# A change to a kernel

A Trainium2 kernel in raw Bass. Each change is traced through the code before it is run; then its result is given, and at the end why.

## The inputs

From the reference program:

~~~python
D_MODEL = 2048
BATCH = 1
SEQ = 256
DEPTH = 1
GRID_W = 64
CTX_LEN = 256
HEAD_DIM = 128
NA_HEADS = 8
RET_HEADS = 8
NA_WIDTH = NA_HEADS * HEAD_DIM
RET_WIDTH = RET_HEADS * HEAD_DIM
MIX_WIDTH = NA_WIDTH + RET_WIDTH
WIN_ROWS = 8
WIN_COLS = 16
RET_CHUNK = 128
ROPE_BASE = 10000.0
N_EXPERTS = 16
EXPERT_FF = 1024
CAPACITY_FACTOR = 2
N_MOD = 6
EPS = 1e-6
NEG_INF = -1e30
KV_COLS = 2 * NA_WIDTH + 2 * RET_WIDTH
IN_COLS = KV_COLS + NA_WIDTH + 2 * RET_WIDTH
LAT_SPLITS = (NA_WIDTH, 2 * NA_WIDTH, 2 * NA_WIDTH + RET_WIDTH, KV_COLS, KV_COLS + NA_WIDTH, KV_COLS + NA_WIDTH + RET_WIDTH)
CTX_KV_SPLITS = (NA_WIDTH, 2 * NA_WIDTH, 2 * NA_WIDTH + RET_WIDTH)
CTX_Q_SPLITS = (NA_WIDTH, NA_WIDTH + RET_WIDTH)
kernel_name = 'hybrid_natten_retention_ecmoe_dit_block'
_drawn_inputs = setup_inputs
def setup_inputs(seed: int = 0) -> dict:
    key = jax.random.key(seed)
    ks = jax.random.split(key, 24)
    f32 = jnp.float32
    def nrm(k, shape, scale):
        return jax.random.normal(k, shape, f32) * scale
    gamma0 = 1.0 - 2.0 ** (-5.0 - jnp.arange(RET_HEADS, dtype=f32))
    decay_logit = jnp.log(gamma0) - jnp.log1p(-gamma0)
    return {
        'x': nrm(ks[0], (BATCH, SEQ, D_MODEL), 1.0),
        'c': nrm(ks[1], (BATCH, D_MODEL), 1.0),
        'ctx': nrm(ks[2], (BATCH, CTX_LEN, D_MODEL), 1.0),
        'c_ctx': nrm(ks[3], (D_MODEL,), 1.0),
        'w_mod': nrm(ks[4], (DEPTH, D_MODEL, N_MOD * D_MODEL), 0.5 * D_MODEL ** -0.5),
        'b_mod': nrm(ks[5], (DEPTH, N_MOD * D_MODEL), 0.02),
        'norm_mix_w': 1.0 + nrm(ks[6], (DEPTH, D_MODEL), 0.02),
        'norm_ffn_w': 1.0 + nrm(ks[7], (DEPTH, D_MODEL), 0.02),
        'w_in': nrm(ks[8], (DEPTH, D_MODEL, IN_COLS), D_MODEL ** -0.5),
        'na_rpb': nrm(ks[9], (DEPTH, NA_HEADS, 2 * WIN_ROWS - 1, 2 * WIN_COLS - 1), 0.1),
        'ret_decay_fwd': decay_logit[None] + nrm(ks[10], (DEPTH, RET_HEADS), 0.1),
        'ret_decay_bwd': decay_logit[None] + nrm(ks[11], (DEPTH, RET_HEADS), 0.1),
        'ret_gn_w': 1.0 + nrm(ks[12], (DEPTH, RET_WIDTH), 0.02),
        'w_out': nrm(ks[13], (DEPTH, MIX_WIDTH, D_MODEL), MIX_WIDTH ** -0.5),
        'w_router': nrm(ks[14], (DEPTH, D_MODEL, N_EXPERTS), D_MODEL ** -0.5),
        'w_gate': nrm(ks[15], (DEPTH, N_EXPERTS, D_MODEL, EXPERT_FF), D_MODEL ** -0.5),
        'w_up': nrm(ks[16], (DEPTH, N_EXPERTS, D_MODEL, EXPERT_FF), D_MODEL ** -0.5),
        'w_down': nrm(ks[17], (DEPTH, N_EXPERTS, EXPERT_FF, D_MODEL), EXPERT_FF ** -0.5),
        'final_norm_w': 1.0 + nrm(ks[18], (D_MODEL,), 0.02),
    }
def setup_inputs(seed=0):
    import zlib
    import numpy as np
    out = dict(_drawn_inputs(seed))
    spreads = {}
    factors = {'b_mod': 3.121,
     'norm_mix_w': 8.0,
     'norm_ffn_w': 8.0,
     'na_rpb': 25.631,
     'ret_gn_w': 8.0,
     'final_norm_w': 8.061}
    for name, (base, spread) in spreads.items():
        noise = np.random.default_rng([zlib.crc32(name.encode()), seed]).standard_normal(out[name].shape)
        drawn = base * np.exp(spread * noise) if base else spread * noise
        out[name] = __import__('jax').numpy.asarray(drawn.astype(out[name].dtype))
    for name, factor in factors.items():
        out[name] = (out[name] * factor).astype(out[name].dtype)
    return out
~~~

## The kernel

This version passes the check below. Parts that the changes do not touch are left out, as marked.

~~~python
from contextlib import ExitStack
import concourse.bass as bass
import numpy as np
from concourse import mybir
F32 = mybir.dt.float32
F32R = mybir.dt.float32r
BF16 = mybir.dt.bfloat16
ALU = mybir.AluOpType
ACT = mybir.ActivationFunctionType
AX_X = mybir.AxisListType.X
P = 128
D = 2048
KC = D // P
SEQ = 256
# ... lines 15 to 25 left out
NB = len(BLOCKS)
NO = D // 512
MOD_BEFORE = 8
# ... lines 29 to 35 left out
MOD_SUMS = {((b, k + 1) if k + 1 < KC else (b + 1, 0)): i for (b, k), (i, c) in MOD_AT.items() if c == KC - 1 and i != ASIDE}
MOD_SUMS[6, KC - 1] = ASIDE
MOD_FINISH = {((b, k + 1) if k + 1 < KC else (b + 1, 0)): i for (b, k), i in MOD_SUMS.items()}
# ... lines 39 to 45 left out
def ffn_dims(k):
    return slice(P * k, P * k + P)
# ... lines 48 to 51 left out
def place(b, k):
    return 2 * k + b if b < PAIRED else CHUNKS * b + k
# ... lines 54 to 59 left out
def query_cols(b, t):
    return slice(SEQ * (t // 2), SEQ * (t // 2) + SEQ) if b == 1 else slice(0, SEQ)
# ... lines 62 to 67 left out
def stream_items():
    items = []
    for i in range(MOD_BEFORE):
        for q in range(4):
            items.append(("mod", i, q))
            if q == 3 and i % 2 == 0:
                items += [("w", b, i // 2) for b in range(PAIRED)]
    for b in range(PAIRED, NB + NO):
        for q in range(4):
            items.append(("w", b, q))
            for k in range(4 * q, 4 * q + 4):
                if (b, k) in MOD_AT and MOD_AT[b, k][1] % 2 == 0:
                    i, c = MOD_AT[b, k]
                    items.append(("mod", i, c // 2))
    return items
def busy_until(item):
# ... lines 84 to 86 left out
    if kind == "mod":
        b, k = MOD_STEPS[KC * (b - MOD_BEFORE) + 2 * q + 1]
        return place(b, k)
    return place(b, 4 * q + 3) - AHEAD
# ... lines 91 to 125 left out
def build(nc, x, x_cols, cond, w_mod_a, w_mod_b, b_row, w_in, rpb, w_out,
          w_gate, w_up, w_down, w_down_last, fw, k_decay, k_small, k_late, out):
# ... lines 128 to 200 left out
    modc = more("modc", [4, KC, 2])
    a2 = more("a2", [KC])
    ss = more("ss", [8])
    rs = more("rs", [8])
    mhalf = more("mhalf", [8])
    nmax = more("nmax", [4])
    psumm = more("psumm", [4])
    prec = more("prec", [4])
    mv = more("mv", [8, 2])
    rg = more("rg", [8])
    assert pos[0] * 1024 + 16512 <= 229368
    ident = small[:, 0:128]
    slots = small[:, 128:160]
    stack = small[:, 160:192]
    sel = small[:, 192:194]
    bcol = small[:, 194:258].rearrange("p (m k) -> p m k", m=4)
    nmc = small[:, 258:274]
    nfc = small[:, 274:290]
    gnc = small[:, 290:298]
    decs = small[:, 298:314]
    cosT = small[:, 314:570].rearrange("p (t d) -> p t d", t=2)
    sinT = small[:, 570:826].rearrange("p (t d) -> p t d", t=2)
    wr = small[:, 826:1082].rearrange("p (k e) -> p k e", k=KC)
    stat = at("stat", 172, [4, 512])
    rstd_b, diag = pb[:, 0, :], pb[:, 1, :]
    wrb = rt[:, 256:512].rearrange("p (k e) -> p k e", k=KC)
    shift_sum, shift_lg = rt[:, 212:228], rt[:, 228:244]
    aff = rt[:, 0:32].rearrange("p (t e) -> p t e", t=2)
    rmax, rsum = rt[:, 32:34], rt[:, 34:36]
    gts = rt[:, 36:68].rearrange("p (t e) -> p t e", t=2)
    sels = rt[:, 68:100].rearrange("p (t e) -> p t e", t=2)
    slotm = rt[:, 100:132].rearrange("p (t e) -> p t e", t=2)
    top8 = rt[:, 132:164]
    eq_b = rt[:, 164:180].bitcast(BF16).rearrange("p (t e) -> p t e", t=2)
    gt_b = rt[:, 180:196].bitcast(BF16).rearrange("p (t e) -> p t e", t=2)
    sel_b = rt[:, 196:212].bitcast(BF16).rearrange("p (t e) -> p t e", t=2)
    bank = [es.enter_context(nc.psum_tensor(f"bank{i}", [P, 512], F32)) for i in range(8)]
    def sem(name):
        return es.enter_context(nc.semaphore(name))
    consts_in = sem("consts_in")
    rows_in = sem("rows_in")
    cond_in = sem("cond_in")
    decay_in = sem("decay_in")
    late_in = sem("late_in")
    fw_in, fw_kept = sem("fw_in"), sem("fw_kept")
    extra_full = sem("extra_full")
    bias_in = sem("bias_in")
    tok_in = [sem(f"tok_in{t}") for t in range(4)]
    ring_full = [sem(f"ring_full{i}") for i in range(12)]
    spare_full = sem("spare_full")
    early_full = sem("early_full")
    half_full = [sem("half_full_a"), sem("half_full_b")]
    acc_zero = sem("acc_zero")
    h_in = sem("h_in")
    out_done = sem("out_done")
    act_link, dve_link, pool_link = sem("act_link"), sem("dve_link"), sem("pool_link")
    squares, folded, token_sq = sem("squares"), sem("folded"), sem("token_sq")
    mean_sq, rstd_ok, diag_ok, rstd_pe, normed = sem("mean_sq"), sem("rstd_ok"), sem("diag_ok"), sem("rstd_pe"), sem("normed")
    rstd_kept = sem("rstd_kept")
    pool_init, c_act = sem("pool_init"), sem("c_act")
    mod_item_used, part_act, part_dve = sem("mod_item_used"), sem("part_act"), sem("part_dve")
    mod_mac = sem("mod_mac")
    mod_small, mod_add, a_ready = sem("mod_small"), sem("mod_add"), sem("a_ready")
    lg_act, lg_dve = sem("lg_act"), sem("lg_dve")
    u_aff, uh_ok, ul_ok = sem("u_aff"), sem("uh_ok"), sem("ul_ok")
    hi_split, lo_split, chunk_used, tile_done = sem("hi_split"), sem("lo_split"), sem("chunk_used"), sem("tile_done")
    ev_act, ev_dve, roped = sem("ev_act"), sem("ev_dve"), sem("roped")
    kq_turned, kq_act, kq_dve = sem("kq_turned"), sem("kq_act"), sem("kq_dve")
    na_score, na_biased, na_exp, na_norm = sem("na_score"), sem("na_biased"), sem("na_exp"), sem("na_norm")
    na_turned, na_pt, na_out, na_mix = sem("na_turned"), sem("na_pt"), sem("na_out"), sem("na_mix")
    powers, masks = sem("powers"), sem("masks")
    ret_score, ret_masked, ret_out, ret_kept = sem("ret_score"), sem("ret_masked"), sem("ret_out"), sem("ret_kept")
    gate_act, ret_var, ret_rstd, ret_gated = sem("gate_act"), sem("ret_var"), sem("ret_rstd"), sem("ret_gated")
    ret_stats, ret_normed = sem("ret_stats"), sem("ret_normed")
    ret_turned, ret_mix_a, ret_mix_d = sem("ret_turned"), sem("ret_mix_a"), sem("ret_mix_d")
    mh_ok, ml_ok = sem("mh_ok"), sem("ml_ok")
    row_in = [sem(f"row_in{n}") for n in range(2)]
    m5_kept, h_ready, h_sq = sem("m5_kept"), sem("h_ready"), sem("h_sq")
    h_turned, ht_act, ht_dve = sem("h_turned"), sem("ht_act"), sem("ht_dve")
    shift_in, shift_pe = sem("shift_in"), sem("shift_pe")
# ... lines 281 to 287 stand in the diff
    f_pre, f_out_a = sem("f_pre"), sem("f_out_a")
    gate_sum = sem("gate_sum")
    f_sq_a, f_mean, f_rstd, f_out = sem("f_sq_a"), sem("f_mean"), sem("f_rstd"), sem("f_out")
    items = stream_items()
    n_items = len(items)
    item_at = {it: n for n, it in enumerate(items)}
    slot, fill, fills, free_at = [], [], [0] * 12, [-99] * 12
    for n, item in enumerate(items):
        kind, b, q = item
        usable = [0, 1, 2, 3]
        if n < item_at["w", PAIRED, 0]:
            usable += [4, 5]
        if n < item_at["w", 2, 2]:
            usable += [6, 10, 11]
        if n < item_at["w", 3, 0]:
            usable.append(7)
        s_ = min(usable, key=lambda i: free_at[i])
        free_at[s_] = busy_until(item)
# ... lines 306 to 311 stand in the diff
    n_even = [sum((tiles_of(i) + 1) // 2 for i in range(b)) for b in range(NB + 1)]
    def wait_evacuated(eng, b, t):
        if b >= NB:
            eng.wait_ge(h_ready, 2 * (b - NB) + t + 1)
        else:
            eng.wait_ge(ev_dve if t % 2 else ev_act, n_even[b] + t // 2 + 1)
    last_user = {}
    before = {}
    for b in range(NB + NO):
        for t in range(tiles_of(b)):
            before[b, t] = last_user.get(bank_of(b, t)) if b != 1 else None
            last_user[bank_of(b, t)] = (b, t)
    n_tile = [sum(tiles_of(i) - 1 for i in range(b)) for b in range(NB + NO + 1)]
    def wait_projected(eng, b, t):
        if t == tiles_of(b) - 1 or b == 1:
            eng.wait_ge(chunk_used, place(b, KC - 1) + 1)
        else:
            eng.wait_ge(tile_done, n_tile[b] + t + 1)
    kq_blocks = [b for b in range(NB) if BLOCKS[b][0] in ("kr", "qr")]
    n_kq = {b: sum(tiles_of(i) for i in kq_blocks if i < b) for b in kq_blocks}
    n_kk = {b: sum(tiles_of(i) for i in kq_blocks if i < b and BLOCKS[i][0][0] == "k") for b in kq_blocks}
    n_qq = {b: n_kq[b] - n_kk[b] for b in kq_blocks}
    ROPED = 2 * sum(1 for i in kq_blocks if BLOCKS[i][0][1] == "r")
    n_rope = {b: 2 * sum(1 for i in kq_blocks if i < b and BLOCKS[i][0][1] == "r") for b in kq_blocks}
    def wait_turned_read(eng, m):
        for b in kq_blocks:
            if n_kq[b] <= m < n_kq[b] + tiles_of(b):
                if BLOCKS[b][0][0] == "k":
                    eng.wait_ge(kq_dve, n_kk[b] + m - n_kq[b] + 1)
                else:
                    eng.wait_ge(kq_act, n_qq[b] + m - n_kq[b] + 1)
    moe_pairs = [2, 3] + sorted(range(2), key=lambda d: max(free_at[2 * d], free_at[2 * d + 1])) + [4, 5]
    RING = len(moe_pairs)
    def slot_buf(s):
        return ring[:, s, :] if s < 8 else (ring_b if s < 10 else ring_c)[:, s % 2, :]
    def ring_place(i):
        return i - (i > SPLIT) - (i > SPARE) - (i > EARLY) - (i > EXTRA)
    def moe_item(g, ei, i):
        first = isinstance(g, int) and g == ei == 0
        if first and i == EARLY:
            return early[:, :], early_full, 16
        if first and i == SPARE:
# ... lines 354 to 364 stand in the diff
        return both.rearrange("p s c -> p (s c)")
    last_bank = (bank[5], bank[7])
    def is_final(g, ei):
        return isinstance(g, int) and g == ei == 3
    def comb_bank(g, ei, cb, t):
        return (bank[cb] if t else bank[6]) if is_final(g, ei) else bank[6 + t]
    def combine_waits(g, ei):
        return ei < 3 and not (isinstance(g, int) and g == 3 and ei == 2)
    OUT_PIECES = ((1, 0, 512), (1, 512, 1280), (1, 1280, D), (0, 1024, D))
    def mod_acc(i):
        return (tmp[:, 0:2, :] if i == ASIDE else part[:, :, :]).rearrange("p a n -> p (a n)")
    x_v = x[0].rearrange("(t p) d -> t p d", p=P)
    out_v = out[0].rearrange("(t p) d -> t p d", p=P)
    block = es.enter_context(nc.Block())
    @block.sync
    def _(sp):
        def expert_item(e, i, at_):
            d = moe_pairs[at_ % RING]
            src = (w_gate, w_up, w_down)[i // 4][bass.ds(e, 1), i % 4]
            sp.dma_start(pair_buf(d), src.rearrange("a p n -> (a p) n")).then_inc(ring_full[2 * d], 16)
        def between(item):
            if item == ("w", NB + 1, 0):
                sp.wait_ge(chunk_used, CHUNKS * NB)
                sp.dma_start(early[:, :], w_down[0, EARLY - 8]).then_inc(early_full, 16)
            if item == ("w", NB + 1, 2):
                sp.wait_ge(ret_out, 8)
                sp.wait_ge(ret_gated, 2)
                expert_item(0, 0, ring_place(0))
            if item == ("w", NB + 2, 0):
                expert_item(0, 1, ring_place(1))
            if item == ("w", NB + 2, 2):
                sp.wait_ge(masks, 8)
                sp.wait_ge(ret_masked, 8)
                sp.dma_start(spare[:, 0:2048], w_up[0, SPARE - 4][:, 0:2048]).then_inc(spare_full, 16)
                sp.dma_start(extra_a[:, :, :].rearrange("p a n -> p (a n)"), w_down[0, EXTRA - 8][:, 0:2048]).then_inc(extra_full, 16)
                sp.wait_ge(roped, ROPED)
                sp.wait_ge(ret_mix_a, 4)
                sp.wait_ge(a_ready, MOD_BEFORE + 1)
                sp.dma_start(extra_b[:, :, :].rearrange("p a n -> p (a n)"), w_down[0, EXTRA - 8][:, 2048:3584]).then_inc(extra_full, 16)
        for j in range(4):
            sp.dma_start(xnT[:, 4 * j:4 * j + 4, :].rearrange("p k t -> p (k t)"), x_cols[j]).then_inc(tok_in[j], 16)
        def row_on_all(cb):
            sp.dma_start(part[:, cb % 2, :], mrow[32 * cb:32 * cb + 32, 0, :].unsqueeze(1).broadcast_to([32, 4, 512])).then_inc(row_in[cb % 2], 16)
        for n, (kind, b, q) in enumerate(items):
            if kind == "w" and (b, q) == (NB + 1, 1):
                sp.wait_ge(mod_small, MOD_BEFORE + 8)
                sp.wait_ge(mod_add, MOD_BEFORE + 8)
                row_on_all(0)
                row_on_all(1)
            if kind == "w" and (b, q) in ((NB + 2, 3), (NB + 3, 2)):
                sp.wait_ge(h_ready, 2 * (b - NB - 1))
                row_on_all(b - NB)
            if fill[n] > 16:
                k0, b0, q0 = items[max(i for i in range(n) if slot[i] == slot[n])]
                if k0 == "mod" and b0 < MOD_BEFORE:
                    sp.wait_ge(mod_item_used, 4 * b0 + q0 + 1)
                elif k0 == "mod":
                    sp.wait_ge(mod_mac, KC * (b0 - MOD_BEFORE) + 2 * q0 + 2)
                else:
                    sp.wait_ge(lo_split, place(b0, 4 * q0 + 3) + 1)
            if kind == "mod" and b < MOD_BEFORE:
                src = w_mod_a[b, q]
            elif kind == "mod":
                src = w_mod_b[b - MOD_BEFORE, q]
            else:
                src = w_in[b, q] if b < NB else w_out[b - NB, q]
            sp.dma_start(slot_buf(slot[n]), src).then_inc(ring_full[slot[n]], 16)
            between((kind, b, q))
        def last_down_item(j):
# ... lines 434 to 457 stand in the diff
            for n in range(18, 30):
                sp.wait_ge(moe_used, e * 12 + (n - RING + 1))
                if n in (20, 24, 28):
                    sp.sem_inc(down_begun, 1)
                expert_item(e + n // 12, n % 12, n - 4)
        for i in range(6, 8):
            sp.wait_ge(moe_used, 12 * (E - 1) + i - RING + 1)
            expert_item(E - 1, i, i - 4)
        for j in range(8):
            if j % 2 == 0:
                sp.wait_ge(moe_used, 12 * (E - 1) + 8 + j // 2 - RING + 1)
            last_down_item(j)
            if j == 1:
                sp.dma_start(mrow[0:P:32, 1, :], fw.rearrange("(q n) -> q n", q=4)).then_inc(fw_in, 16)
        for i, (t, c0, c1) in enumerate(OUT_PIECES):
            sp.wait_ge(f_out, i + 1)
            sp.dma_start(out_v[t][:, c0:c1], h2n[:, t, c0:c1]).then_inc(out_done, 16)
        sp.wait_ge(out_done, 16 * (len(OUT_PIECES) + 1))
    @block.tensor
    def _(pe):
        mm = nc.tensor.matmul
        def mod_item(i, q):
            if i >= 2 and q == 0:
                pe.wait_ge(mod_add, i - 1)
            wait_item(pe, ("mod", i, q))
            w = slot_buf(slot[item_at["mod", i, q]]).rearrange("p (k c) -> p k c", k=4)
            for quad in range(4):
                last = mm(bank[6 + i % 2][32 * quad:32 * quad + 32, :], csT[:, 4 * q + quad, :],
                          w[:, quad, :], start=q == 0, stop=q == 3)
            last.then_inc(mod_item_used, 1)
        def mod_sums(i):
            if i < MOD_BEFORE:
                if i == 0:
                    pe.wait_ge(consts_in, 16)
                pe.wait_ge(part_act, i + 1)
                for j in range(4):
                    last = mm(bank[6 + i % 2][:, 2 * j:2 * j + 2], part[:, i % 2, P * j:P * j + P], sel, start=True, stop=True)
            else:
                pe.wait_ge(mod_mac, KC * (i - MOD_BEFORE + 1))
                pe.wait_ge(mod_add, i)
                acc = mod_acc(i)
                for half in range(2):
                    if (i - 4) // 2 in (2, 5):
                        quad = 2 * (i % 2) + half
                        last = mm(bank[7][32 * quad:32 * quad + 32, :], ones[:, 0:32], acc[:, 512 * half:512 * half + 512], start=True, stop=True)
                    else:
                        for i2 in range(4 * half, 4 * half + 4):
                            last = mm(bank[7][:, 2 * i2:2 * i2 + 2], acc[:, ffn_dims(i2)], ones[:, 0:2], start=True, stop=True)
            last.then_inc(mod_small, 1)
        def project(b, k, tiles=None):
            cidx = place(b, k)
            if b == 0:
                pe.wait_ge(ul_ok, k + 1)
            if b == NB:
                pe.wait_ge(ml_ok, k + 1)
            pe.wait_ge(lo_split, cidx + 1)
            wh, wl = whl[:, cidx % (AHEAD + 1), 0, :], whl[:, cidx % (AHEAD + 1), 1, :]
            hi, lo = (uh, ul) if b < NB else (mh, ml)
            for t in range(tiles_of(b)) if tiles is None else tiles:
                if k == 0 and before[b, t]:
                    wait_evacuated(pe, *before[b, t])
                ps = bank[bank_of(b, t)][:, :]
                cols = slice(P * t, P * t + P)
                if is_direct(b):
                    n = SEQ if BLOCKS[b][0] == "qn" else 2 * SEQ
                    to = ps[:, query_cols(b, t)] if BLOCKS[b][0] == "qn" else ps
                    shared = b == 1
                    mm(to, wh[:, cols], hi[:, k, 0:n], start=k == 0 and not (shared and t >= 2), stop=False)
                    mm(to, wl[:, cols], hi[:, k, 0:n], start=False, stop=False)
                    last = mm(to, wh[:, cols], lo[:, k, 0:n], start=False, stop=k == KC - 1 and not (shared and t < 2))
                else:
                    mm(ps, hi[:, k, cols], wh, start=k == 0, stop=False)
                    mm(ps, hi[:, k, cols], wl, start=False, stop=False)
                    last = mm(ps, lo[:, k, cols], wh, start=False, stop=k == KC - 1)
                if t == tiles_of(b) - 1:
                    last.then_inc(chunk_used, 1)
                elif k == KC - 1:
                    last.then_inc(tile_done, 1)
        def turn_tile(b, i):
            m, t = n_kq[b] + i, turn_order(b)[i]
# ... lines 538 to 618 left out
        def keep_clock(n, b=3):
            for _ in range(n):
# ... lines 621 to 708 left out
                if prev in RET_BLOCKS and k == 8:
                    ret_turn(RET_BLOCKS[prev])
                if b > NB and k == 4:
                    turn_stream(b - NB - 1)
                if b == NB + 1 and k == 9:
                    pe.wait_ge(shift_in, 1)
                    pe.wait_ge(ht_act, 1)
                    mm(bank[6][:, 0:E], ones[:, :], shift_sum, start=True, stop=True).then_inc(shift_pe, 1)
        for j in range(NO - 1):
            router_chunks(j)
        turn_stream(NO - 1)
        router_chunks(NO - 1).then_inc(lg_pe, 1)
        pe.wait_ge(lg_copied, 1)
        for t in range(2):
            last = mm(bank[5][:, E * t:E * t + E], lpart[:, P * t:P * t + P], stack[:, 0:E], start=True, stop=True)
        last.then_inc(r_pe, 1)
        keep_clock(6)
        pe.wait_ge(r_dve, 2)
        for t in range(2):
            last = nc.tensor.transpose(bank[0][0:E, P * t:P * t + P], aff[:, t, :], ident)
        last.then_inc(r_pe, 1)
        keep_clock(19)
        pe.wait_ge(r_dve, 3)
        for i in range(2):
            for t in range(2):
                last = nc.tensor.transpose(bank[1][:, E * (2 * i + t):E * (2 * i + t) + E],
                                           affT[0:16, 1 + i, P * t:P * t + P], ident[0:16, 0:16])
        last.then_inc(r_pe, 1)
        pe.wait_ge(r_dve, 4)
        pe.wait_ge(late_in, 32)
        for t in range(2):
            srcs = [(ones_b, eq_b[:, 0, :])] * (t == 1) + [(tri_b, eq_b[:, t, :]), (ones_b, gt_b[:, 0, :]), (ones_b, gt_b[:, 1, :])]
            for i, (l, r) in enumerate(srcs):
                last = mm(bank[4][:, E * t:E * t + E], l[:, :], r, start=i == 0, stop=i == len(srcs) - 1)
        last.then_inc(r_pe, 1)
        keep_clock(3)
        pe.wait_ge(r_dve, 5)
        for t in range(2):
            srcs = [(ones_b, sel_b[:, 0, :])] * (t == 1) + [(tri_b, sel_b[:, t, :])]
            for i, (l, r) in enumerate(srcs):
                last = mm(bank[5][:, E * t:E * t + E], l[:, :], r, start=i == 0, stop=i == len(srcs) - 1)
        last.then_inc(r_pe, 1)
        keep_clock(4)
        def gather(g, j):
            for k in range(2 * j, 2 * j + 2):
                for t in range(2):
                    last = mm(bank[2 + j % 2][:, P * (k % 2):P * (k % 2) + P], h[:, t, ffn_dims(k)],
                              ohr[:, t, bass.ds(g * P, P)], start=t == 0, stop=t == 1)
            last.then_inc(gathered, 1)
        def combine(g, ei, cb, tiles=(0, 1)):
            pe.wait_ge(y_ok, g * 16 + (4 * ei + cb + 2))
            if is_final(g, ei):
                pe.wait_ge(comb_add, g * 32 + (8 * ei + max(2 * cb, 1)))
            for t in tiles:
                if not is_final(g, ei):
                    pe.wait_ge(comb_add, g * 32 + max(8 * ei + 2 * cb + t, 1))
                mm(comb_bank(g, ei, cb, t)[:, :], gcur[:, P * t:P * t + P], yy[:, cb, :],
                   start=True, stop=True).then_inc(comb, 1)
        pe.wait_ge(r_dve, 6)
        pe.sem_inc(summed, 1)
        pe.sem_inc(comb, 1)
        def down_rows(g, ei):
            for j in range(4):
                if isinstance(g, int) and g == ei == 0 and 8 + j == EXTRA:
                    pe.wait_ge(extra_full, 48)
                    pieces = extra
                else:
                    buf, full, count = moe_item(g, ei, 8 + j)
                    pe.wait_ge(full, count)
                    pieces = [buf[:, 512 * p:512 * p + 512] for p in range(8)]
                for r in (2 * j, 2 * j + 1):
                    for cb in range(4):
                        quad = (r + cb) % 4
                        last = mm(bank[cb][32 * quad:32 * quad + 32, :], hT[:, r, :], pieces[4 * (r % 2) + cb],
                                  start=r < 4, stop=r >= 4)
                last.then_inc(moe_used, 1)
            if not combine_waits(g, ei):
                for cb in range(4):
                    combine(g, ei, cb)
        def down_columns(g, ei):
# ... lines 789 to 795 stand in the diff
                              start=r == 0, stop=r == 1)
                last.then_inc(moe_used, 1)
                if j in (2, 4):
                    combine(g, ei, cb - 1)
                if j == 6:
                    combine(g, ei, 2, (0,))
            combine(g, ei, 2, (1,))
            pe.wait_ge(y_ok, g * 16 + (4 * ei + 5))
            for t in range(2):
                mm(last_bank[t][:, :], gcur[:, P * t:P * t + P], yy[:, 3, :], start=False, stop=True).then_inc(comb, 1)
        def spread_gates(g, ei):
            pe.wait_ge(g_ok, g * 4 + (ei + 1))
            mm(bank[5][:, 0:SEQ], spread[:, ei, :], tg[:, :], start=True, stop=True).then_inc(g_pe, 1)
        def sum_quads(first, end):
            for i in range(first, end):
                last = mm(bank[4][:, CAP * i:CAP * i + CAP], gup[:, i // 4, P * (i % 4):P * (i % 4) + P], stack,
                          start=True, stop=True)
            return last
        def first_item(g):
            (buf, full, count), = moe_parts(g, 0, 0)
            pe.wait_ge(full, count)
            for two in range(2):
                if two:
                    pe.wait_ge(xg_dve, g * 8 + 2)
                for half in range(2):
# ... lines 821 to 826 stand in the diff
            final = isinstance(g, int) and g == ei == 3
            if final:
                pe.wait_ge(comb_add, g * 32 + (8 * ei + 1))
            elif ei:
                if isinstance(g, int) and g == 0 and ei == 1:
                    keep_clock(10, 7)
                pe.wait_ge(y_ok, g * 16 + (4 * ei + 1))
            for m in range(2):
                for j in range(4):
                    if ei == 0 and m == 0:
                        if j == 0:
                            gather(g, 0)
                        gather(g, 2 * j + 1)
                        pe.wait_ge(xg_dve, g * 8 + (2 * j + 1))
                        if first and j == 0:
                            first_item(g)
                            gather(g, 2)
                            continue
                        if j < 3:
                            gather(g, 2 * j + 2)
                        pe.wait_ge(xg_dve, g * 8 + (2 * j + 2))
                    i = 4 * m + j
                    parts = moe_parts(g, ei, i)
                    for _, full, count in parts:
                        pe.wait_ge(full, count)
                    of = 4 // len(parts)
                    for half in range(2):
                        for kk in range(4):
                            last = mm(bank[2 * m + half][32 * kk:32 * kk + 32, :],
                                      xg[:, 4 * j + kk, CAP * ei:CAP * ei + CAP],
                                      parts[kk // of][0][:, kk % of, 512 * half:512 * half + 512],
                                      start=j == 0, stop=j == 3)
                    last.then_inc(moe_used, 1)
                    if ei and m == 0 and combine_waits(g, ei - 1):
                        combine(g, ei - 1, j)
                    if final and i in (1, 2):
                        keep_clock(8, 7)
                    if final and i in (3, 4):
                        keep_clock(10 if i != 4 else 4, 7)
                    if final and i in (5, 6):
                        if i == 5:
                            pe.wait_ge(g_ok, g * 4 + (ei + 2))
                        mm(last_bank[i - 5][:, :], ident, h[:, i - 5, 1536:D], start=True, stop=False)
                        keep_clock(6, 6)
                    if final and i == 4:
                        spread_gates(g, ei)
                        pe.wait_ge(gu_act, g * 8 + (2 * ei + 1))
                        pe.wait_ge(gu_dve, g * 8 + (2 * ei + 1))
                        pe.wait_ge(hid_ok, g * 4 + (ei + 1))
                        sum_quads(0, 8).then_inc(gate_sum, 1)
            if ei == 0:
                pe.wait_ge(g_ok, g * 4 + (ei + 1))
                pe.wait_ge(og_ok, g + 1)
                for t in range(2):
                    last = nc.tensor.transpose(bank[5][:, SEQ + P * t:SEQ + P * t + P], oha[:, t, :], ident)
                last.then_inc(og_pe, 1)
                if first:
                    pe.wait_ge(gu_dve, 1)
                    keep_clock(3, 1)
                pe.wait_ge(tg_ok, g + 1)
            if not final:
                spread_gates(g, ei)
            pe.wait_ge(gu_act, g * 8 + (2 * ei + 2))
            pe.wait_ge(gu_dve, g * 8 + (2 * ei + 2))
            pe.wait_ge(hid_ok, g * 4 + (ei + 1))
            sum_quads(8 if final else 0, 16).then_inc(summed, 1)
            if first:
                keep_clock(5, 1)
            pe.wait_ge(hid_ok, g * 4 + (ei + 2))
            pe.wait_ge(g_ok, g * 4 + (ei + 2))
            down(g, ei)
        pe.wait_ge(y_ok, 1)
        for ei in range(4):
            expert(0, ei, down_rows)
        with pe.Fori(1, 3) as g:
            pe.wait_ge(y_ok, g * 16 + 1)
            for ei in range(4):
                expert(g, ei, down_rows)
        pe.wait_ge(comb_add, 3 * 32 + 1)
        for ei in range(4):
            expert(3, ei, down_columns if ei == 3 else down_rows)
    @block.scalar
    def _(act):
# ... lines 910 to 935 left out
        def split(b, k):
            cidx = place(b, k)
            if k % 4 == 0:
                wait_item(act, ("w", b, k // 4))
            if cidx > AHEAD:
                act.wait_ge(chunk_used, cidx - AHEAD)
            n = item_at["w", b, k // 4]
            a(whl[:, cidx % (AHEAD + 1), 0, :], slot_buf(slot[n])[:, 512 * (k % 4):512 * (k % 4) + 512], ACT.Copy).then_inc(hi_split, 1)
        def evacuate(b):
            kind = BLOCKS[b][0][0]
            for t in range(0, tiles_of(b), 2):
                wait_projected(act, b, t)
                if is_direct(b):
# ... lines 949 to 954 left out
                    continue
# ... lines 956 to 972 left out
        def query_tile(b, t):
            act.wait_ge(kq_turned, n_kq[b] + t + 1)
            src = bank[6 + (n_kq[b] + t) % 2][:, :].rearrange("p (h n) -> p h n", h=4)
            a(qT[:, :, P * t:P * t + P], src, ACT.Copy, scale=SCALE).then_inc(kq_act, 1)
# ... lines 977 to 981 left out
        def na_keep(g, u):
            act.wait_ge(na_turned, 8 * g + u + 1)
            src = bank[6][:, :].rearrange("p (k n) -> p k n", k=4)
            a(pT[:, (u // 2) % 2, :, P * (u % 2):P * (u % 2) + P], src, ACT.Copy).then_inc(na_pt, 1)
# ... lines 986 to 998 left out
        def ret_keep(g, hh):
# ... lines 1000 to 1003 left out
            src = bank[6 + hh % 2][:, 0:SEQ].rearrange("p (t e) -> p t e", t=2)
            a(pb[:, :, P * hh:P * hh + P], src, ACT.Copy).then_inc(ret_kept, 1)
        def ret_mixed(g, half):
            act.wait_ge(ret_turned, g + 1)
            hn = 8 + 4 * g + 2 * half
            a(mixT[:, hn, :], bank[6 + half][:, 0:SEQ], ACT.Copy, scale=gnc[:, hn - 8:hn - 7]).then_inc(ret_mix_a, 1)
# ... lines 1010 to 1022 left out
        def mix_upper(k):
# ... lines 1024 to 1031 left out
            act.wait_ge(chunk_used, CHUNKS * (NB - 1) + k // 2 + 1)
# ... lines 1033 to 1055 left out
        for b in range(PAIRED, NB + NO):
            prev = b - 1
            for k in range(KC):
# ... lines 1059 to 1099 left out
                if b == NB and k == 2:
                    act.wait_ge(chunk_used, CHUNKS * NB)
# ... lines 1102 to 1121 left out
        def keep_half(g, ei, m):
            act.wait_ge(moe_used, g * 48 + (12 * ei + 4 * m + 4))
# ... lines 1124 to 1129 left out
        def group(g):
            act.wait_ge(og_pe, g + 1)
            a(tg[:, :], bank[5][:, SEQ:2 * SEQ], ACT.Copy).then_inc(tg_ok, 1)
            for ei in range(4):
                keep_half(g, ei, 0)
                if isinstance(g, int) and g == ei == 3:
# ... lines 1136 to 1145 left out
        for i in range(8):
            cb, t = i // 2, i % 2
            if cb == 3:
                act.wait_ge(comb, E * 8 - 8 + i + 2)
                src = last_bank[t][:, :]
            else:
                act.wait_ge(comb_add, E * 8 - 8 + i + 2)
                src = h[:, t, 512 * cb:512 * cb + 512]
            a(tmp[:, t, :], src, ACT.Square, accum_out=ss[:, 4 * t + cb:4 * t + cb + 1]).then_inc(f_sq_a, 1)
# ... lines 1155 to 1162 left out
    def _(dve):
# ... lines 1164 to 1193 left out
        def mod_finish(i):
# ... lines 1195 to 1202 left out
            elif m in (2, 5):
                if i == MOD_BEFORE:
                    dve.wait_ge(rows_in, 32)
                for half in range(2):
                    r = 32 * (2 * (i % 2) + half)
# ... lines 1208 to 1214 left out
        def mod_multiply(i, k):
# ... lines 1216 to 1220 left out
            w = slot_buf(slot[n])[:, 1024 * (k % 2):1024 * (k % 2) + 1024]
# ... lines 1222 to 1228 left out
        def norm_scale(i):
            dve.wait_ge(mod_add, i + 1)
            ks = slice(2 * i, 2 * i + 2)
# ... lines 1232 to 1236 left out
        def split(b, k):
            cidx = place(b, k)
            n = item_at["w", b, k // 4]
            dve.wait_ge(hi_split, cidx + 1)
            v.tensor_tensor(whl[:, cidx % (AHEAD + 1), 1, :], slot_buf(slot[n])[:, 512 * (k % 4):512 * (k % 4) + 512],
                            whl[:, cidx % (AHEAD + 1), 0, :].bitcast(F32), ALU.subtract).then_inc(lo_split, 1)
        def evacuate(b):
            kind = BLOCKS[b][0][0]
            for t in range(1, tiles_of(b), 2):
                wait_projected(dve, b, t)
                if is_direct(b):
# ... lines 1248 to 1253 left out
                    continue
# ... lines 1255 to 1269 left out
        def key_tile(b, i):
            t = turn_order(b)[i]
            dve.wait_ge(kq_turned, n_kq[b] + i + 1)
            src = bank[6 + (n_kq[b] + i) % 2][:, :].rearrange("p (h n) -> p h n", h=4)
            v.tensor_copy(kT[:, :, P * t:P * t + P], src).then_inc(kq_dve, 1)
# ... lines 1275 to 1326 left out
        def ret_mixed(g, half):
            dve.wait_ge(ret_turned, g + 1)
            dve.wait_ge(ret_mix_a, 2 * g + half + 1)
            hn = 9 + 4 * g + 2 * half
            v.tensor_scalar(mixT[:, hn, :], bank[6 + half][:, SEQ:512], gnc[:, hn - 8:hn - 7], None, ALU.mult).then_inc(ret_mix_d, 1)
# ... lines 1332 to 1341 left out
        def keep_stream(cb):
# ... lines 1343 to 1345 left out
            src = bank[1 if cb == NO - 1 else 7][:, :].rearrange("p (k n) -> p k n", k=2)
            v.tensor_copy(hTT[:, 4 * cb + 2:4 * cb + 4, :], src).then_inc(ht_dve, 1)
# ... lines 1348 to 1446 left out
        dve.wait_ge(r_pe, 1)
# ... lines 1448 to 1458 left out
        dve.wait_ge(r_pe, 2)
# ... lines 1460 to 1467 left out
        dve.wait_ge(r_pe, 3)
# ... lines 1469 to 1474 left out
        dve.wait_ge(r_pe, 4)
# ... lines 1476 to 1480 left out
        dve.wait_ge(r_pe, 5)
# ... lines 1482 to 1503 left out
        def scattered(g, ei, cb, into_acc=False, tiles=(0, 1)):
# ... lines 1505 to 1508 left out
        def down_rows(g, ei):
            dve.wait_ge(m5_kept, 4)
            dve.wait_ge(moe_used, g * 48 + (12 * ei + 12))
            for cb in range(4):
                weighted(cb)
            into_acc = not isinstance(g, int)
# ... lines 1515 to 1518 left out
        def down_columns(g, ei):
            for cb in range(4):
                if cb == 3:
                    scattered(g, ei, 2, tiles=(0,))
                dve.wait_ge(moe_used, g * 48 + (12 * ei + 2 * cb + 10))
# ... lines 1524 to 1527 left out
        def tokens(g, first, end):
            for j in range(first, end):
# ... lines 1530 to 1540 left out
        def expert(g, ei, down):
            def keep_half(m):
                dve.wait_ge(moe_used, g * 48 + (12 * ei + 4 * m + 4))
# ... lines 1544 to 1546 left out
            final = isinstance(g, int) and g == ei == 3
# ... lines 1548 to 1574 left out
        for ei in range(4):
# ... lines 1576 to 1589 left out
    def _(pool):
# ... lines 1591 to 1633 left out
        def mix_lower(k):
            pool.wait_ge(mh_ok, k + 1)
            pool.wait_ge(chunk_used, CHUNKS * (NB - 1) + KC // 2 + k // 2 + 1)
            gp.tensor_tensor(ml[:, k, :], mixT[:, k, :], mh[:, k, :].bitcast(F32), ALU.subtract).then_inc(ml_ok, 1)
        def head_root(n):
            pool.wait_ge(ret_var, n + 1)
            cs = slice(2 * (n % 4), 2 * (n % 4) + 2)
# ... lines 1641 to 1660 left out
        pool.wait_ge(moe_used, SPLIT + 1)
# ... lines 1662 to 1664 left out
        pool.wait_ge(moe_used, EARLY + 1)
# ... lines 1666 to 1668 left out
        pool.wait_ge(moe_used, EXTRA + 1)
# ... lines 1670 to 1674 left out
        for i in range(6):
            cb, t = i // 2, i % 2
            pool.wait_ge(comb_add, E * 8 - 8 + i + 2)
            cs = slice(512 * cb, 512 * cb + 512)
# ... lines 1679 to 1682 left out
def kernel(**inputs):
    import concourse.bacc as bacc
    from concourse.bass_utils import run_bass_kernel_spmd
    def cols(a):
# ... lines 1687 to 1700 left out
    small = [consts["small"], cols(b_mod[0]), cols(b_mod[1]), cols(b_mod[3]), cols(b_mod[4]),
             cols(inputs["norm_mix_w"]), cols(inputs["norm_ffn_w"]), cols(inputs["ret_gn_w"]),
             mine(inputs["ret_decay_fwd"], 8), mine(inputs["ret_decay_bwd"], 8), consts["turn"], router]
    last_down = np.asarray(inputs["w_down"])[0, E - 1]
    tokens = np.concatenate([np.asarray(inputs["x"])[0], np.asarray(inputs["ctx"])[0]], 0)
    arrays = {
        "x": inputs["x"], "x_cols": tokens.T.reshape(4, 4, P, 512).transpose(0, 2, 1, 3).reshape(4, P, 2048),
        "cond": np.concatenate([cols(inputs["c"]), cols(inputs["c_ctx"])], 1),
# ... lines 1709 to 1717 left out
        "w_gate": wide_items(inputs["w_gate"]), "w_up": wide_items(inputs["w_up"]), "w_down": wide_items(inputs["w_down"]),
# ... lines 1719 to 1724 left out
    for name, a in arrays.items():
# ... lines 1726 to 1732 left out
~~~

## The check

Each version is built for the chip and then run in the instruction-level simulator with its race detector on. The run must end, and the outputs must be finite and agree with the reference within bounds. A version can fail by a data race, a semaphore race, a deadlock, NaN or inf, wrong values, a read of memory that it has not written, or a refusal by the build. The simulator fills memory that was never written with NaN and refuses most reads of bytes that still belong to an earlier tile.

## Change 1, to the kernel above

~~~diff
--- before.py
+++ after.py
@@ -281,7 +281,8 @@
     r_pe, r_dve, r_act = sem("r_pe"), sem("r_dve"), sem("r_act")
     lg_pe, lg_copied = sem("lg_pe"), sem("lg_copied")
     og_ok, og_pe, tg_ok = sem("og_ok"), sem("og_pe"), sem("tg_ok")
-    down_begun = sem("down_begun")
+    part_full = {d: [sem(f"part_full{d}_{s}") for s in range(2)] for d in (0, 1, 4)}
+    down_begun, first_half = sem("down_begun"), sem("first_half")
     moe_used, gathered, xg_dve = sem("moe_used"), sem("gathered"), sem("xg_dve")
     gu_act, gu_dve, summed, silu_ok, hid_ok = sem("gu_act"), sem("gu_dve"), sem("summed"), sem("silu_ok"), sem("hid_ok")
     g_pe, g_ok, y_ok, comb, comb_add = sem("g_pe"), sem("g_ok"), sem("y_ok"), sem("comb"), sem("comb_add")
@@ -306,6 +307,8 @@
         fills[s_] += 16
         slot.append(s_)
         fill.append(fills[s_])
+    for s_ in (0, 2, 8):
+        fills[s_] -= 16
     def wait_item(eng, item):
         n = item_at[item]
         eng.wait_ge(ring_full[slot[n]], fill[n])
@@ -354,11 +357,16 @@
             return spare[:, :], spare_full, 32
         n = ring_place(i) if first else i - 4
         d = moe_pairs[n % RING]
-        return pair_buf(d), ring_full[2 * d], g * (16 * 8) + (fills[2 * d] + 16 * (2 * ei + n // RING + 1))
+        halved = 16 if n % RING == 0 and not (first and n == 0) else 0
+        return pair_buf(d), ring_full[2 * d], g * (16 * 8) + (fills[2 * d] + 16 * (2 * ei + n // RING + 1) + halved)
     def moe_parts(g, ei, i):
         if isinstance(g, int) and g == ei == 0 and i == SPLIT:
             return [(halves[s].rearrange("p (k c) -> p k c", k=2), half_full[s], 16) for s in range(2)]
         buf, full, count = moe_item(g, ei, i)
+        if isinstance(g, int) and g == ei == 0 and moe_pairs[ring_place(i) % RING] in part_full and ring_place(i) < RING:
+            k_pieces = buf.rearrange("p (k c) -> p k c", k=4)
+            full = part_full[moe_pairs[ring_place(i)]]
+            return [(k_pieces[:, 2 * s:2 * s + 2], full[s], 16) for s in range(2)]
         return [(buf.rearrange("p (k c) -> p k c", k=4), full, count)]
     def pair_buf(d):
         both = ring[:, 2 * d:2 * d + 2, :] if d < 4 else (ring_b if d == 4 else ring_c)[:, :, :]
@@ -434,24 +442,46 @@
             s = 2 * moe_pairs[(4 + j // 2) % RING] + j % 2
             sp.dma_start(slot_buf(s), w_down_last[j]).then_inc(ring_full[s], 16)
         ring_items = [i for i in range(18) if i not in (SPLIT, SPARE, EARLY, EXTRA)]
+        first_of = {moe_pairs[ring_place(i)]: i for i in ring_items[2:RING]}
+        def half_item(d, half):
+            i = first_of[d]
+            cols = slice(2048 * half, 2048 * half + 2048)
+            src = (w_gate, w_up, w_down)[i // 4][0, i % 4]
+            sp.dma_start(pair_buf(d)[:, cols], src[:, cols]).then_inc(part_full[d][half], 16)
+        assert sorted(slot[n_items - 4:]) == [0, 1, 2, 3]
+        for n in range(n_items - 4, n_items):
+            _, b0, q0 = items[n]
+            if q0 == 2:
+                sp.wait_ge(chunk_used, place(b0, 7) + 1)
+                half_item(4, 0)
+            sp.wait_ge(lo_split, place(b0, 4 * q0 + 3) + 1)
+            half_item(slot[n] // 2, slot[n] % 2)
         for i in ring_items[2:RING]:
             d = moe_pairs[ring_place(i)]
             if d < 2:
-                for s in (2 * d, 2 * d + 1):
-                    _, b0, q0 = items[max(n for n in range(n_items) if slot[n] == s)]
-                    sp.wait_ge(lo_split, place(b0, 4 * q0 + 3) + 1)
+                continue
             if d == 4:
                 sp.wait_ge(chunk_used, CHUNKS * (NB + NO))
                 sp.dma_start(extra_c[:, :], w_down[0, EXTRA - 8][:, 3584:4096]).then_inc(extra_full, 16)
                 for s in range(2):
                     sp.dma_start(halves[s][:, :], w_gate[0, SPLIT][:, 2048 * s:2048 * s + 2048]).then_inc(half_full[s], 16)
-            if d == 5:
-                sp.wait_ge(r_pe, 1)
+                half_item(4, 1)
+                continue
+            sp.wait_ge(r_pe, 1)
             expert_item(0, i, ring_place(i))
         sp.wait_ge(h_sq, 2 * NO)
         sp.wait_ge(r_pe, 1)
         sp.dma_start(spare[:, 2048:], w_up[0, SPARE - 4][:, 2048:]).then_inc(spare_full, 16)
-        for n in ring_items[RING:]:
+        n = ring_items[RING]
+        for half in range(2):
+            if half == 0:
+                sp.wait_ge(first_half, 1)
+            else:
+                sp.wait_ge(moe_used, ring_items[0] + 1)
+            cols = slice(2048 * half, 2048 * half + 2048)
+            sp.dma_start(pair_buf(moe_pairs[0])[:, cols],
+                         (w_gate, w_up, w_down)[n % 12 // 4][n // 12, n % 4][:, cols]).then_inc(ring_full[2 * moe_pairs[0]], 16)
+        for n in ring_items[RING + 1:]:
             sp.wait_ge(moe_used, ring_items[ring_place(n) - RING] + 1)
             expert_item(n // 12, n % 12, ring_place(n))
         with sp.Fori(0, E - 2) as e:
@@ -789,7 +819,7 @@
             for j in range(8):
                 cb, r = j // 2, j % 2
                 s = 2 * moe_pairs[(4 + j // 2) % RING] + j % 2
-                pe.wait_ge(ring_full[s], 16 * 8 * g + fills[s] + 16 * (2 * ei + (4 + j // 2) // RING + 1) if j % 2 == 0 else fills[s] + 16)
+                pe.wait_ge(ring_full[s], 16 * 8 * g + fills[s] + 16 * (2 * ei + (4 + j // 2) // RING + 1 + (s == 2 * moe_pairs[0])) if j % 2 == 0 else fills[s] + 16)
                 w = slot_buf(s).rearrange("p (k c) -> p k c", k=4)
                 for kk in range(4):
                     last = mm(bank[cb][32 * kk:32 * kk + 32, :], hT[:, 4 * r + kk, :], w[:, kk, :],
@@ -821,6 +851,8 @@
                     for kk in (2 * two, 2 * two + 1):
                         last = mm(bank[half][32 * kk:32 * kk + 32, :], xg[:, kk, 0:CAP],
                                   buf[:, kk, 512 * half:512 * half + 512], start=True, stop=False)
+                if two == 0:
+                    last.then_inc(first_half, 1)
             last.then_inc(moe_used, 1)
         def expert(g, ei, down):
             first = isinstance(g, int) and g == ei == 0
~~~

### Trace

1. Hunks in order.
 - Semaphores: adds `part_full[d][s]` for d in (0, 1, 4), and `first_half`.
 - `fills[0]`, `fills[2]`, `fills[8]` each drop by 16.
 - `moe_item`: adds `halved` (16) to the count where `n % RING == 0`, except for the first item.
 - `moe_parts`: splits first-round items of pairs 0, 1, 4 into two k-pieces with their own semaphores.
 - Sync queue: `half_item` loads, a loop over the last four stream items, pair 2's first reload in two halves.
 - `down_columns`: the wait count gains one step for pair 2.
 - `first_item`: the last matmul of `two == 0` raises `first_half`.

2. Semaphore supply. The printed declarations come to roughly 130 with the seven new ones. The Trainium skill's overview gives the 256 on the core, of which some are reserved, so there is likely room.

3. Do the reduced `fills` agree with what is posted? `RING` is 6 and `moe_pairs` is [2, 3, {0,1}, 4, 5]. Pairs 0, 1 and 4 post their first fill on `part_full`, so item m of such a pair (m ≥ 1) leaves `ring_full[2d]` at the old fills plus 16·m. The new count is (old − 16) + 16·(m+1), which is equal. Slot 8: place 10 is ei=1, i=2, n=−2, `n // RING` = −1, giving −16 + 16·2 = 16, exactly the one posted fill. The projection waits use `fill[n]`, which was stored before the subtraction. Odd slots keep their own `fills`. The negative constant at slot 8 never forms a wait for the first fill, because `moe_parts` takes that one.

4. Does pair 2 count right? Item 0 posts 16; place 6 posts 16 twice. The place 6 wait is `fills[4]` + 16·2 + 16 = +48, equal to 16 + 32. Place 12 (ei=1, i=4, n=0, not first): 16·(2+0+1) + 16 = 64, equal to 48 + 16. A middle trip adds 128 per group: 48 items over 6 pairs is 8 fills. Two halves share one semaphore in flight, and the Trainium skill's DMA page warns that an intermediate value then proves nothing. The only wait in that span asks for the full +48, and the earlier +16 was passed before either half could start, since `first_half` follows it on PE. No ambiguous wait arises.

5. `down_columns`, last expert (g=3, ei=3). j=0: s=8, count 384 − 16 + 16·7 = 480; its overall place is 184, the pair's 31st fill, of which 30 post here: 480. j=2: s=10, 384 + 112 = 496 above fills, 31 fills. j=4: s=4, 384 + 16·(6+1+1+1) = 528; 32 fills plus one extra post is 33·16 = 528. j=6: s=6, 384 + 128 = 512, 32 fills. All match, and odd j still takes the first post above `fills[s]`.

6. The halves of pair 2. `pair_buf(2)` is 4096 columns, seen as k=4 by 1024. `two == 0` reads kk 0 and 1, columns 0 to 2047; half 0 rewrites just those after `first_half`. The increment sits after the `half` loop, so it is on the last of those eight matmuls, and the TensorE page says matmuls complete in program order. Half 1 waits for `moe_used` at `ring_items[0] + 1`, raised after `two == 1`. The matmuls of `two == 1` read columns 2048 upward, disjoint from half 0. The source: places 0 to 5 hold three gate and three up items (one each is taken by `SPLIT` and `SPARE`), so place 6 is a down item of expert 0, and `[n % 12 // 4][n // 12, n % 4]` selects `w_down[0, ...]`, as `expert_item` would.

7. Loads into slots 0 to 3. Are the last four items the output blocks' q 0 to 3? Sync waits `mod_small` for `MOD_BEFORE + 8` at ("w", NB+1, 1), which would hang the passing code if mod items came later, so the tail is (NB+3, 0..3). Only slots 0 to 3 are usable there and `free_at` rises with each item, so the choice is round robin and the assert holds. `half_item(slot // 2, slot % 2)` writes columns 2048·(slot%2), which is that slot itself. The wait is `lo_split` at `place(b0, 4*q0+3) + 1`; DVE reads the slot there after `hi_split`, so both readers are done. The removed loop held the same waits.

8. Pair 4's early half is the boldest access. The old load waited for `chunk_used` at `CHUNKS * (NB + NO)`; now `half_item(4, 0)` waits only for chunks 0 to 7 of the last block. What lives under `ring_b[:, 0, :]`? The allocation is left out. Those 2048 columns are eight chunks of 256, exactly the size of `mh[:, 0:8, :]` or `ml[:, 0:8, :]`, whose final reader is `project` at k ≤ 7, where `last.then_inc(chunk_used, 1)` covers it. The wait fits such an overlay, though the address is not shown. Half 1 keeps the full wait. Sync passes chunk 7 before the `lo_split` of q=2, and PE needs no later Sync load to get there, so no cycle forms.

9. `moe_parts` readers. For pairs 0, 1 and 4 it gives two pieces; `of` becomes 2 and `parts[kk // of][0][:, kk % of, ...]` covers kk 0 to 3. Each piece waits for 16 on its own semaphore, posted once. `first_item` unpacks one part: item 0 is pair 2, outside `part_full`.

10. Is the `SPARE` item caught by the new test by mistake? `ring_place(SPARE)` is SPARE − 1. With 7 it is 6, not below `RING`; with 6 it names pair 5, outside `part_full`. With 4 or 5 it would wait on a ring pair's semaphores instead of `spare_full`. The value is left out. The second part of `spare` is loaded after every first-round ring item, which suits a late up item, 6 or 7. `SPLIT` returns earlier, and `EARLY` and `EXTRA` go through `down_rows`, which does not call `moe_parts`.

11. Remaining order: of `ring_items[2:RING]`, pairs 0 and 1 continue, pair 4 continues after its second half, and pair 5 alone reaches `r_pe`, as before. `extra_c` and `halves` keep their wait.

12. No printed line shows a fault. The riskiest new access is the early write into `ring_b`, covered by the `chunk_used` wait for chunk 7 if the overlay is the chunk buffer its size suggests; the value of `SPARE` is the second doubt. The forecast is a pass.

Verdict before the run: it passes the check (chance of passing: 81 in 100).

### Result

The version passed the check.

## Why change 1 passed

A near version failed with a semaphore race:

~~~text
SemaphoreRace: Activation (I-7868) waits for semaphore $115 ring_full2 >= 560, which can be met by SP (I-478) (incremented it to 560) and also by SP (I-482) (incremented it to 576): on hardware the wait may pass after either.
~~~

From that version to this one:

~~~diff
--- before.py
+++ after.py
@@ -282,4 +282,5 @@
     lg_pe, lg_copied = sem("lg_pe"), sem("lg_copied")
     og_ok, og_pe, tg_ok = sem("og_ok"), sem("og_pe"), sem("tg_ok")
+    part_full = {d: [sem(f"part_full{d}_{s}") for s in range(2)] for d in (0, 1, 4)}
     down_begun, first_half = sem("down_begun"), sem("first_half")
     moe_used, gathered, xg_dve = sem("moe_used"), sem("gathered"), sem("xg_dve")
@@ -308,5 +309,5 @@
         fill.append(fills[s_])
     for s_ in (0, 2, 8):
-        fills[s_] += 16
+        fills[s_] -= 16
     def wait_item(eng, item):
         n = item_at[item]
@@ -363,4 +364,8 @@
             return [(halves[s].rearrange("p (k c) -> p k c", k=2), half_full[s], 16) for s in range(2)]
         buf, full, count = moe_item(g, ei, i)
+        if isinstance(g, int) and g == ei == 0 and moe_pairs[ring_place(i) % RING] in part_full and ring_place(i) < RING:
+            k_pieces = buf.rearrange("p (k c) -> p k c", k=4)
+            full = part_full[moe_pairs[ring_place(i)]]
+            return [(k_pieces[:, 2 * s:2 * s + 2], full[s], 16) for s in range(2)]
         return [(buf.rearrange("p (k c) -> p k c", k=4), full, count)]
     def pair_buf(d):
@@ -443,5 +448,5 @@
             cols = slice(2048 * half, 2048 * half + 2048)
             src = (w_gate, w_up, w_down)[i // 4][0, i % 4]
-            sp.dma_start(pair_buf(d)[:, cols], src[:, cols]).then_inc(ring_full[2 * d], 16)
+            sp.dma_start(pair_buf(d)[:, cols], src[:, cols]).then_inc(part_full[d][half], 16)
         assert sorted(slot[n_items - 4:]) == [0, 1, 2, 3]
         for n in range(n_items - 4, n_items):
~~~

The riskiest point is which semaphore a half load posts on. `half_item(slot[n] // 2, slot[n] % 2)` reloads one slot of a pair as soon as that slot's own `lo_split` is reached; the sibling slot may still hold a stream item that Activation has yet to wait for in `wait_item`.

The near version posted both halves on `ring_full[2 * d]`, the even slot's stream semaphore. The message names the result: Activation waits `ring_full2 >= 560`, which SP I-478 meets (560) and SP I-482 meets too (576). Likely I-478 is the last stream load of slot 2 and I-482 the half that goes into slot 3; the message names neither load, and the slot order is not printed. The rule comes from the message: on hardware the wait may pass after either increment. The Trainium skill's DMA page agrees: two DMAs in flight on one semaphore can fill each other's count.

This version posts on `part_full[d][half]`, one semaphore per half. `moe_parts` waits for 16 on each, and `fills[s_] -= 16` takes the absent first fill out of later counts. Pair 2 still posts two halves on `ring_full[4]`, but item 0's wait is passed before `first_half` rises, and place 6's wait needs both halves.

The trace in hindsight. The forecast was right. Step 9 decided it ("waits for 16 on its own semaphore"), with the counts of steps 3 to 5, which recount correctly. Step 4 gave the danger of a shared semaphore, but for pair 2 alone; the trace did not say why one would fail for the half loads into slots 0 to 3: step 3 notes that stream waits use the stored `fill[n]`, but not that a sibling half could meet one.

Step 2, "roughly 130 with the seven new ones": the printed declarations give 132 before and 139 after, still under the 256 on the core, of which some are reserved. Step 6, "the last of those eight matmuls": `two == 0` issues four (two halves by two kk).

Step 8's overlay under `ring_b` and step 10's `SPARE` rested on left-out lines; the pass settles both for the simulator only.

To carry over. When a load is split so that each half starts as its own slot falls free, check that neither half posts on a semaphore that still has a pending wait for the other slot's earlier data, unless the half is ordered after the increments that this wait counts, and then recount every later wait on the old semaphore.
